# A change to a kernel

A Trainium2 kernel in Tile for eight cores. Each change is traced through the code before it is run; then its result is given, and at the end why.

## The inputs

From the reference program:

~~~python
D_MODEL = 1024
BATCH = 1
SEQ = 1024
DEPTH = 1
CHUNK = 64
N_META = 16
N_SB_HEADS = 8
SB_HEAD_DIM = 64
SB_WIDTH = N_SB_HEADS * SB_HEAD_DIM
CONV_CHANNELS = 512
CONV_KERNEL = 31
MIX_WIDTH = SB_WIDTH + CONV_CHANNELS
IN_COLS = 3 * SB_WIDTH + 2 * CONV_CHANNELS
D_FF = ((8 * D_MODEL // 3 + 255) // 256) * 256
QUERY_BLOCK = 128
EPS = 1e-6
kernel_name = "hybrid_stickbreak_conformer_conv_block"
_drawn_inputs = setup_float32
def setup_float32(seed: int = 0) -> dict:
    key = jax.random.key(0)
    ks = jax.random.split(key, 16)
    f32 = jnp.float32
    nrm = lambda k, shape, s: jax.random.normal(k, shape, f32) * s
    return {
        "x": jax.random.normal(ks[0], (BATCH, SEQ, D_MODEL), f32),
        "meta_tokens": nrm(ks[1], (N_META, D_MODEL), 1.0),
        "mix_norm_g": 1.0 + nrm(ks[2], (DEPTH, D_MODEL), 0.02),
        "w_in": nrm(ks[3], (DEPTH, D_MODEL, IN_COLS), D_MODEL ** -0.5),
        "conv_dw_w": nrm(ks[4], (DEPTH, CONV_KERNEL, CONV_CHANNELS), CONV_KERNEL ** -0.5),
        "conv_dw_b": nrm(ks[5], (DEPTH, CONV_CHANNELS), 0.02),
        "conv_ln_g": 1.0 + nrm(ks[6], (DEPTH, CONV_CHANNELS), 0.02),
        "conv_ln_b": nrm(ks[7], (DEPTH, CONV_CHANNELS), 0.02),
        "w_out": nrm(ks[8], (DEPTH, MIX_WIDTH, D_MODEL), MIX_WIDTH ** -0.5),
        "ffn_norm_g": 1.0 + nrm(ks[9], (DEPTH, D_MODEL), 0.02),
        "w_gate": nrm(ks[10], (DEPTH, D_MODEL, D_FF), D_MODEL ** -0.5),
        "w_up": nrm(ks[11], (DEPTH, D_MODEL, D_FF), D_MODEL ** -0.5),
        "w_down": nrm(ks[12], (DEPTH, D_FF, D_MODEL), D_FF ** -0.5),
        "final_norm_g": 1.0 + nrm(ks[13], (D_MODEL,), 0.02),
    }
def setup_float32(seed=0):
    import zlib
    import numpy as np
    out = dict(_drawn_inputs(seed))
    spreads = {}
    factors = {'mix_norm_g': 4.137,
     'conv_dw_b': 3.813,
     'conv_ln_g': 15.863,
     'conv_ln_b': 36.056,
     'ffn_norm_g': 4.37,
     'final_norm_g': 20.543}
    for name, (base, spread) in spreads.items():
        noise = np.random.default_rng([zlib.crc32(name.encode()), seed]).standard_normal(out[name].shape)
        drawn = base * np.exp(spread * noise) if base else spread * noise
        out[name] = __import__('jax').numpy.asarray(drawn.astype(out[name].dtype))
    for name, factor in factors.items():
        out[name] = (out[name] * factor).astype(out[name].dtype)
    return out
def setup_inputs():
    return {k: jnp.asarray(v).astype(jnp.bfloat16) for k, v in setup_float32(0).items()}
~~~

## The kernel

This version passes the check below. Lines that stand in the diff are not repeated here, as marked.

~~~python
import concourse.bass as bass
import concourse.tile as tile
from concourse import mybir
from concourse.kernels.custom_comms.mesh import (
    tile_mesh_allgather_device,
    tile_mesh_alltoall_device,
)
BF = mybir.dt.bfloat16
F32 = mybir.dt.float32
AF = mybir.ActivationFunctionType
OP = mybir.AluOpType
GROUPS = [list(range(8))]
EPS = 1e-6
D = 1024
KT = 8
NT = 1040
FF = 2816
NEG = -1.0e30
# ... lines 19 to 24 stand in the diff
def kernel(tc, ins, outs):
    nc = tc.nc
# ... lines 27 to 378 stand in the diff
~~~

## The check

Each version is built for the chip and then run in the instruction-level simulator with its race detector on. The run must end, and the outputs must be finite and agree with the reference within bounds. A version can fail by a data race, a semaphore race, a deadlock, NaN or inf, wrong values, a read of memory that it has not written, or a refusal by the build. The simulator fills memory that was never written with NaN and refuses most reads of bytes that still belong to an earlier tile. Tile gives a tile its slot at its first write; tiles of one tag take their slots in the order in which the code first writes them, while other ready work may be reordered; a deadlock over slots is found when the kernel is built.

## Change 1, to the kernel above

~~~diff
--- before.py
+++ after.py
@@ -19,6 +19,7 @@
 def input_shard_spec():
     ax = ("core_a", "core_b", "hbm")
     return {
+        "x": (None, ax, None),
         "conv_dw_w": (None, None, ax),
         "conv_dw_b": (None, ax),
     }
@@ -27,352 +28,414 @@
     out = outs[0]
     x = ins["x"][0]
     meta = ins["meta_tokens"]
-    pid = nc.sync.partition_id()
-    pid_a = nc.scalar.partition_id()
     SZ = 190 * 1024
     with tc.sbuf_pool(name="s", bufs=1) as sp:
-        WG, WU, WO, WD = 0, 45056, 90112, 106496
-        R2 = WD + 45056
+        WG, WU, WD, WO = 0, 45056, 90112, 135168
+        R2 = WO + 16384
         class Region:
-            def __init__(self, base):
-                self.at = base
-            def tile(self, shape, dt, name, bufs=1):
+            def __init__(self, base, end):
+                self.at, self.end = base, end
+            def size(self, shape, dt):
                 n = 1
                 for k in shape[1:]:
                     n *= k
                 n *= 4 if dt == F32 else 2
-                n = -(-n // 32) * 32
-                t = sp.tile(shape, dt, name=name, offset=self.at, bufs=bufs)
-                self.at += n * bufs
-                assert self.at <= SZ, (name, self.at)
+                return -(-n // 32) * 32
+            def tile(self, shape, dt, name):
+                n = self.size(shape, dt)
+                t = sp.tile(shape, dt, name=name, offset=self.at, bufs=1)
+                self.at += n
+                assert self.at <= self.end, (name, self.at)
                 return t
             def ring(self, shape, dt, name, bufs):
-                n = 1
-                for k in shape[1:]:
-                    n *= k
-                n *= 4 if dt == F32 else 2
-                n = -(-n // 32) * 32
+                n = self.size(shape, dt)
                 base = self.at
                 self.at += n * bufs
-                assert self.at <= SZ, (name, self.at)
+                assert self.at <= self.end, (name, self.at)
                 cnt = [0]
                 def get():
                     i = cnt[0]
                     cnt[0] += 1
                     return sp.tile(shape, dt, name=f"{name}_{i}", offset=base + (i % bufs) * n)
                 return get
-        C = Region(R2)
+        C = Region(R2, SZ)
+        xown = C.tile([128, D], BF, "xown")
         ident = C.tile([128, 128], BF, "ident")
+        ones = C.tile([128, 1], BF, "ones")
         mhalf = C.tile([128, 1], F32, "mhalf")
-        mixed = C.tile([128, 8, 128], BF, "mixed")
-        xown = C.tile([128, D], BF, "xown")
-        gfb = C.tile([128, D], BF, "gfb")
-        lngf = C.tile([128, 8], F32, "lngf")
-        lnbf = C.tile([128, 8], F32, "lnbf")
+        scr = C.tile([128, 2], F32, "scr")
+        gfb = C.tile([128, 8], BF, "gfb")
+        gf = C.tile([128, 8], F32, "gf")
+        lng = C.tile([128, 4], BF, "lng")
+        lnb = C.tile([128, 4], BF, "lnb")
+        lngf = C.tile([128, 4], F32, "lngf")
+        lnbf = C.tile([128, 4], F32, "lnbf")
+        gm = C.tile([128, KT], BF, "gm")
+        glb = C.tile([128, D], BF, "glb")
+        apk = C.tile([128, 8, 128], BF, "apk")
+        cmx = C.tile([128, 4, 128], BF, "cmx")
         R3 = C.at
-        A = Region(R3)
-        B = Region(WD)
+        B = Region(R3, SZ)
+        A = Region(WD, WD + 45056)
+        hmA = B.tile([128, 4, 128], BF, "hmA")
+        hmB = B.tile([128, 4, 128], BF, "hmB")
+        hallA = B.tile([128, 8, 4, 128], BF, "hallA")
+        hallB = B.tile([128, 8, 4, 128], BF, "hallB")
         win = B.tile([128, KT, 5, 64], BF, "win")
-        xring = B.ring([128, D], BF, "xt", 5)
-        hnT = B.tile([128, KT, NT], BF, "hnT")
-        jring = B.ring([128, D], BF, "junk", 2)
-        xsring = B.ring([128, D], BF, "xs", 2)
-        cpay = B.tile([64, 8, 128], BF, "cpay")
-        assert B.at <= R2, B.at
-        qT = A.tile([64, NT], BF, "qT")
+        hmeta = B.tile([128, KT, 16], BF, "hmeta")
+        sgring = B.ring([64, 512], F32, "sg", 2)
+        mt = B.tile([16, D], BF, "mt")
+        mxs = B.tile([16, D], BF, "mxs")
+        print("proj end", B.at, SZ, flush=True)
+        junk = sp.tile([128, D], BF, name="junk", offset=WD + 32000)
+        xs = sp.tile([128, D], BF, name="xs", offset=WD + 34048)
+        qT = A.tile([64, D], BF, "qT")
         kT = A.tile([64, NT], BF, "kT")
         vsb = A.tile([128, 9, 64], BF, "vsb")
         U = A.tile([128, 15 + NT // 2], BF, "U")
         sw = A.tile([128, 16, 2, 64], BF, "sw")
-        omring = A.ring([128, NT + 1], F32, "om", 2)
-        wring = A.ring([128, NT], BF, "w", 2)
-        wTring = A.ring([128, 9, 128], BF, "wT", 2)
-        apay = A.tile([64, 8, 128], BF, "apay")
-        crecv = A.tile([64, 8, 128], BF, "crecv")
-        sgring = A.ring([64, 256], F32, "sg", 2)
-        ssr = A.ring([128, 1], F32, "ssq", 3)
-        ss2r = A.ring([128, 1], F32, "ss2", 3)
-        rsr = A.ring([128, 1], F32, "rs", 3)
         mask = A.tile([128, 128], BF, "mask")
         i2 = A.tile([128, 64], BF, "i2")
         dw = A.tile([31, 2, 64], BF, "dw")
         w2 = A.tile([128, 32], BF, "w2")
         dwb = A.tile([128, 1], BF, "dwb")
         dwbf = A.tile([128, 1], F32, "dwbf")
-        gm = A.tile([128, KT], BF, "gm")
-        gmf = A.tile([128, KT], F32, "gmf")
-        lng = A.tile([128, 8], BF, "lng")
-        lnb = A.tile([128, 8], BF, "lnb")
+        sm = A.tile([128, 8], F32, "sm")
+        sm2 = A.tile([128, 8], F32, "sm2")
         st6 = A.tile([128, 6], F32, "st6")
-        mv = A.tile([128, 2], F32, "mv")
-        ve = A.tile([128, 1], F32, "ve")
-        lr = A.tile([128, 1], F32, "lr")
+        mv = A.tile([128, 4], F32, "mv")
+        omring = A.ring([128, NT + 1], F32, "om", 2)
+        wring = A.ring([128, NT], BF, "w", 2)
+        wTring = A.ring([128, 9, 128], BF, "wT", 2)
+        apay = A.tile([64, 8, 128], BF, "apay")
+        cpay = A.tile([64, 8, 128], BF, "cpay")
+        crecv = A.tile([64, 8, 128], BF, "crecv")
         cn = A.tile([128, 512], BF, "cn")
-        print("att end", A.at, flush=True)
-        toff = lambda t: 0 if t == 0 else 16 + (t - 1) * 128
-        tlen = lambda t: 16 if t == 0 else 128
+        ysg = A.tile([128, 4, 128], BF, "ysg")
+        yv = A.tile([128, 4, 128], BF, "yv")
+        print("att end", A.at, WD + 45056, flush=True)
+        wo = sp.tile([128, KT, D], BF, name="wo", offset=WO)
+        wg = sp.tile([128, KT, FF], BF, name="wg", offset=WG)
+        wu = sp.tile([128, KT, FF], BF, name="wu", offset=WU)
+        chunks = [(i * 512, min(512, FF - i * 512)) for i in range(6)]
         with tc.psum_pool(name="pa", bufs=2) as pp:
-            xt = {}
-            def load_x(t):
-                xt[t] = xring()
-                if t == 0:
-                    nc.sync.dma_start(out=xt[t][:16, :], in_=meta[:, :])
-                else:
-                    nc.sync.dma_start(out=xt[t][:], in_=x[(t - 1) * 128 : t * 128, :])
+            nc.sync.dma_start(out=xown[:], in_=x[:, :])
+            nc.scalar.dma_start(out=mt[:], in_=meta[:, :])
+            nc.scalar.dma_start(out=gm[:], in_=ins["mix_norm_g"][0].rearrange("(kt p) -> p kt", p=128), allow_slow_non_contiguous=True)
+            pid = nc.sync.partition_id()
             win_src = ins["w_in"][0].rearrange("(kt p) (f e) -> p kt f e", p=128, f=5)
-            load_x(0)
-            load_x(1)
-            load_x(2)
-            for kt in range(KT):
-                nc.scalar.dma_start(out=win[:, kt], in_=win_src[:, kt, :, bass.ds(pid_a * 64, 64)])
-            for t in range(3, 9):
-                load_x(t)
+            for f in range(5):
+                nc.sync.dma_start(out=win[:, :, f], in_=win_src[:, :, f, bass.ds(pid * 64, 64)])
+            nc.vector.memset(scr[:], 0.0)
+            nc.vector.memset(mhalf[:], -0.5)
+            nc.vector.memset(ones[:], 1.0)
+            nc.vector.memset(mask[:], 0.0)
+            nc.vector.memset(w2[:], 0.0)
+            nc.vector.memset(U[:, 0:15], 0.0)
+            nc.scalar.activation(scr[:, 1:2], scr[:, 0:1], AF.Sigmoid)
             nc.gpsimd.memset(ident[:], 1.0)
             nc.gpsimd.affine_select(ident[:], ident[:], pattern=[[1, 128]], compare_op=OP.is_equal, fill=0.0, base=0, channel_multiplier=-1)
-            nc.vector.memset(mhalf[:], -0.5)
-            nc.gpsimd.dma_start(out=gm[:], in_=ins["mix_norm_g"][0].rearrange("(kt p) -> p kt", p=128), allow_slow_non_contiguous=True)
-            nc.vector.tensor_copy(gmf[:], gm[:])
+            for k in range(2):
+                nc.gpsimd.dma_start(out=dw[:, k], in_=ins["conv_dw_w"][0])
+            nc.gpsimd.affine_select(mask[:], mask[:], pattern=[[-1, 128]], compare_op=OP.is_gt, fill=NEG, base=0, channel_multiplier=1)
+            def rstd(dst, tmp, src, n):
+                nc.gpsimd.tensor_scalar(tmp, src, EPS, None, op0=OP.add)
+                nc.gpsimd.tensor_tensor(out=dst, in0=tmp, in1=mhalf[:n], op=OP.pow)
+            nc.scalar.activation(junk[:], xown[:], AF.Square, scale=1.0 / 32.0, accum_out=sm[:, 0:1])
+            rstd(sm[:, 2:3], sm[:, 1:2], sm[:, 0:1], 128)
+            hp = pp.tile([128, KT, 128], BF, name="hp", tag="tp", bufs=1)
+            for half, dst in enumerate((hmA, hmB)):
+                s = slice(half * 512, half * 512 + 512)
+                nc.vector.tensor_scalar(xs[:, s], xown[:, s], sm[:, 2:3], None, op0=OP.mult)
+                for kt in range(half * 4, half * 4 + 4):
+                    nc.tensor.transpose(hp[:, kt], xs[:, kt * 128 : (kt + 1) * 128], ident[:])
+                nc.vector.tensor_copy(dst[:], hp[:, half * 4 : half * 4 + 4])
+            nc.vector.memset(wo[:, 0, 0:1], 0.0)
+            with tc.collective(replica_groups=GROUPS, shared_outs=[hallA[:], hallB[:]], sems=2) as cc:
+                s0, s1 = cc.sems
+                cc.remote_dma_broadcast_einops(hallA[:].rearrange("p r k t -> p r (k t)"), hmA[:].rearrange("p k t -> p (k t)"), remote_sem=s0, repeat="R p f -> S p R f")
+                cc.remote_dma_broadcast_einops(hallB[:].rearrange("p r k t -> p r (k t)"), hmB[:].rearrange("p k t -> p (k t)"), remote_sem=s1, repeat="R p f -> S p R f")
+                cc.wait_inc(s0, 16, acquire=[hallA[:]])
+                cc.wait_inc(s1, 16, acquire=[hallB[:]])
+            nc.scalar.activation(junk[:16], mt[:], AF.Square, scale=1.0 / 32.0, accum_out=sm2[:16, 0:1])
+            rstd(sm2[:16, 2:3], sm2[:16, 1:2], sm2[:16, 0:1], 16)
+            nc.vector.tensor_scalar(mxs[:], mt[:], sm2[:16, 2:3], None, op0=OP.mult)
+            mp = pp.tile([128, KT, 16], BF, name="mp", tag="av", bufs=1)
             for kt in range(KT):
-                nc.vector.tensor_scalar(win[:, kt], win[:, kt], gmf[:, kt : kt + 1], None, op0=OP.mult)
-            nc.vector.memset(U[:, 0:15], 0.0)
-            nc.vector.memset(w2[:], 0.0)
-            nc.vector.memset(mask[:], 0.0)
-            def late_constants():
-                nc.gpsimd.affine_select(mask[:], mask[:], pattern=[[-1, 128]], compare_op=OP.is_gt, fill=NEG, base=0, channel_multiplier=1)
-                for k in range(2):
-                    nc.gpsimd.dma_start(out=dw[:, k], in_=ins["conv_dw_w"][0])
-                dwb_src = ins["conv_dw_b"][0].rearrange("(c o) -> c o", o=1)
-                nc.gpsimd.dma_start(out=dwb[0:64], in_=dwb_src, allow_slow_non_contiguous=True)
-                nc.gpsimd.dma_start(out=dwb[64:128], in_=dwb_src, allow_slow_non_contiguous=True)
-                nc.gpsimd.dma_start(out=lng[64:128], in_=ins["conv_ln_g"][0].rearrange("(r c) -> c r", c=64), allow_slow_non_contiguous=True)
-                nc.gpsimd.dma_start(out=lnb[64:128], in_=ins["conv_ln_b"][0].rearrange("(r c) -> c r", c=64), allow_slow_non_contiguous=True)
-                nc.vector.tensor_copy(dwbf[:], dwb[:])
-                nc.vector.tensor_copy(lngf[64:128], lng[64:128])
-                nc.vector.tensor_copy(lnbf[64:128], lnb[64:128])
-                nc.vector.tensor_copy(i2[0:64], ident[0:64, 0:64])
-                nc.vector.tensor_copy(i2[64:128], ident[64:128, 64:128])
-                wt = pp.tile([128, 32], BF, name="wt", tag="av", bufs=1)
-                nc.tensor.transpose(wt[:, 0:31], dw[:].rearrange("j a c -> j (a c)"), ident[0:31, 0:31])
-                nc.vector.tensor_copy(w2[0:64, 1:32], wt[0:64, 0:31])
-                nc.vector.tensor_copy(w2[64:128, 0:31], wt[64:128, 0:31])
-                for p2 in range(2):
-                    st = 1 - p2
-                    w2v = w2[:].rearrange("p (d two) -> p d two", two=2)[:, :, st : st + 1]
-                    nc.gpsimd.tensor_tensor(
-                        out=sw[:, :, p2, :],
-                        in0=i2[:].unsqueeze(1).broadcast_to([128, 16, 64]),
-                        in1=w2v.broadcast_to([128, 16, 64]),
-                        op=OP.mult,
-                    )
-            def norm_tile(t):
-                n = tlen(t)
-                junk, ssq, ss2, rs, xs = jring(), ssr(), ss2r(), rsr(), xsring()
-                nc.scalar.activation(junk[:n], xt[t][:n], AF.Square, scale=1.0 / 32.0, accum_out=ssq[:n])
-                nc.gpsimd.tensor_scalar(ss2[:n], ssq[:n], EPS, None, op0=OP.add)
-                nc.gpsimd.tensor_tensor(out=rs[:n], in0=ss2[:n], in1=mhalf[:n], op=OP.pow)
-                nc.vector.tensor_scalar(xs[:n], xt[t][:n], rs[:n], None, op0=OP.mult)
-                tp = pp.tile([128, KT, 128], BF, name="tp", tag="tp", bufs=2)
-                for kt in range(KT):
-                    nc.tensor.transpose(tp[:, kt, :n], xs[:n, kt * 128 : (kt + 1) * 128], ident[:n, :n])
-                if t % 2 == 0:
-                    nc.vector.tensor_copy(hnT[:, :, toff(t) : toff(t) + n], tp[:, :, :n])
-                else:
-                    nc.scalar.copy(hnT[:, :, toff(t) : toff(t) + n], tp[:, :, :n])
-            def project(o, n, tiles):
-                qk = pp.tile([128, 512], F32, name="qk", tag="mm", bufs=2)
-                for kt in range(KT):
-                    nc.tensor.matmul(qk[:, :n], lhsT=win[:, kt, 0:2].rearrange("p a b -> p (a b)"), rhs=hnT[:, kt, o : o + n], start=kt == 0, stop=kt == KT - 1)
-                nc.scalar.copy(qT[:, o : o + n], qk[0:64, :n])
-                nc.vector.tensor_copy(kT[:, o : o + n], qk[64:128, :n])
-                vp = pp.tile([128, 2, 64], F32, name="vp", tag="av", bufs=1)
-                for j, t in enumerate(tiles):
-                    m = tlen(t)
-                    for kt in range(KT):
-                        nc.tensor.matmul(vp[:m, j], lhsT=hnT[:, kt, toff(t) : toff(t) + m], rhs=win[:, kt, 2], start=kt == 0, stop=kt == KT - 1)
-                if tiles[0] == 0:
-                    for j, t in enumerate(tiles):
-                        m = tlen(t)
-                        nc.vector.tensor_copy(vsb[:m, t], vp[:m, j])
-                else:
-                    nc.vector.tensor_copy(vsb[:, tiles[0] : tiles[0] + len(tiles)], vp[:, : len(tiles)])
-            def project_conv(o, n):
-                cc = pp.tile([128, 512], F32, name="cc", tag="mm", bufs=2)
-                for kt in range(KT):
-                    nc.tensor.matmul(cc[:, :n], lhsT=win[:, kt, 3:5].rearrange("p a b -> p (a b)"), rhs=hnT[:, kt, o : o + n], start=kt == 0, stop=kt == KT - 1)
+                nc.tensor.transpose(mp[:, kt], mxs[:, kt * 128 : (kt + 1) * 128], ident[:16, :16])
+            nc.vector.tensor_copy(hmeta[:], mp[:])
+            for f in range(5):
+                nc.vector.tensor_tensor(out=win[:, :, f], in0=win[:, :, f], in1=gm[:].unsqueeze(2).broadcast_to([128, KT, 64]), op=OP.mult)
+            wos = ins["w_out"][0].rearrange("(kt p) n -> p kt n", p=128)
+            for kt in (4, 5, 6, 7, 0, 1, 2, 3):
+                nc.sync.dma_start(out=wo[:, kt], in_=wos[:, kt])
+            wgs = ins["w_gate"][0].rearrange("(kt p) n -> p kt n", p=128)
+            wus = ins["w_up"][0].rearrange("(kt p) n -> p kt n", p=128)
+            wlist = []
+            for (o, n) in chunks:
+                for dst, src in ((wg, wgs), (wu, wus)):
+                    for k in range(0, KT, 2):
+                        wlist.append((dst[:, k : k + 2, o : o + n], src[:, k : k + 2, o : o + n]))
+            wpos = [0]
+            def weights(upto):
+                for d, s in wlist[wpos[0] : upto]:
+                    nc.sync.dma_start(out=d, in_=s)
+                wpos[0] = max(wpos[0], upto)
+            weights(18)
+            dwb_src = ins["conv_dw_b"][0].rearrange("(c o) -> c o", o=1)
+            nc.gpsimd.dma_start(out=dwb[0:64], in_=dwb_src, allow_slow_non_contiguous=True)
+            nc.gpsimd.dma_start(out=dwb[64:128], in_=dwb_src, allow_slow_non_contiguous=True)
+            nc.vector.tensor_copy(i2[0:64], ident[0:64, 0:64])
+            nc.vector.tensor_copy(i2[64:128], ident[64:128, 64:128])
+            wt = pp.tile([128, 32], BF, name="wt", tag="av", bufs=1)
+            nc.tensor.transpose(wt[:, 0:31], dw[:].rearrange("j a c -> j (a c)"), ident[0:31, 0:31])
+            nc.vector.tensor_copy(w2[0:64, 1:32], wt[0:64, 0:31])
+            nc.vector.tensor_copy(w2[64:128, 0:31], wt[64:128, 0:31])
+            for p2 in range(2):
+                st = 1 - p2
+                w2v = w2[:].rearrange("p (d two) -> p d two", two=2)[:, :, st : st + 1]
+                nc.gpsimd.tensor_tensor(
+                    out=sw[:, :, p2, :],
+                    in0=i2[:].unsqueeze(1).broadcast_to([128, 16, 64]),
+                    in1=w2v.broadcast_to([128, 16, 64]),
+                    op=OP.mult,
+                )
+            nc.vector.tensor_copy(dwbf[:], dwb[:])
+            nc.gpsimd.dma_start(out=lng[:], in_=ins["conv_ln_g"][0].rearrange("(j p) -> p j", p=128), allow_slow_non_contiguous=True)
+            nc.gpsimd.dma_start(out=lnb[:], in_=ins["conv_ln_b"][0].rearrange("(j p) -> p j", p=128), allow_slow_non_contiguous=True)
+            nc.gpsimd.dma_start(out=gfb[:], in_=ins["ffn_norm_g"][0].rearrange("(kt p) -> p kt", p=128), allow_slow_non_contiguous=True)
+            nc.gpsimd.dma_start(out=glb[:], in_=ins["final_norm_g"].rearrange("(o n) -> o n", o=1).broadcast_to([128, D]))
+            def hseg(kt, g):
+                src = hallA if kt < 4 else hallB
+                return src[:, 4 * g : 4 * g + 4, kt % 4, :]
+            def htile(kt, r):
+                src = hallA if kt < 4 else hallB
+                return src[:, r, kt % 4, :]
+            def wcol(kt, f):
+                return win[:, kt, f : f + 2].rearrange("p a b -> p (a b)")
+            mq = pp.tile([128, 3, 64], F32, name="mq", tag="av", bufs=1)
+            for kt in range(KT):
+                nc.tensor.matmul(mq[:, 0, 0:16], lhsT=wcol(kt, 0), rhs=hmeta[:, kt], start=kt == 0, stop=kt == KT - 1)
+            for kt in range(KT):
+                nc.tensor.matmul(mq[:16, 1, :], lhsT=hmeta[:, kt], rhs=win[:, kt, 2], start=kt == 0, stop=kt == KT - 1)
+            for kt in range(KT):
+                nc.tensor.matmul(mq[:, 2, 0:16], lhsT=wcol(kt, 3), rhs=hmeta[:, kt], start=kt == 0, stop=kt == KT - 1)
+            nc.vector.tensor_copy(kT[:, 0:16], mq[64:128, 0, 0:16])
+            nc.vector.tensor_copy(vsb[:16, 0], mq[:16, 1, :])
+            def gate(src, n, s0):
                 sg = sgring()
-                nc.scalar.activation(sg[:, :n], cc[64:128, :n], AF.Sigmoid)
-                h = o // 2
+                nc.scalar.activation(sg[:, :n], src[64:128], AF.Sigmoid)
                 for p in range(2):
                     nc.vector.tensor_tensor(
-                        out=U[p * 64 : (p + 1) * 64, 15 + h : 15 + h + n // 2],
-                        in0=cc[0:64, :n].rearrange("c (s two) -> c s two", two=2)[:, :, p],
+                        out=U[p * 64 : (p + 1) * 64, 15 + s0 : 15 + s0 + n // 2],
+                        in0=src[0:64].rearrange("c (s two) -> c s two", two=2)[:, :, p],
                         in1=sg[:, :n].rearrange("c (s two) -> c s two", two=2)[:, :, p],
                         op=OP.mult,
                     )
-            def attend(i):
+            gate(mq[:, 2, 0:16], 16, 0)
+            qk = [pp.tile([128, 512], F32, name=f"qk{g}", tag="mm", bufs=4) for g in range(2)]
+            for kh in range(2):
+                for g in range(2):
+                    for kt in range(kh * 4, kh * 4 + 4):
+                        nc.tensor.matmul(qk[g][:], lhsT=wcol(kt, 0), rhs=hseg(kt, g), start=kt == 0, stop=kt == KT - 1)
+            for g in (1, 0):
+                nc.vector.tensor_copy(kT[:, 16 + 512 * g : 528 + 512 * g], qk[g][64:128])
+                nc.scalar.copy(qT[:, 512 * g : 512 * g + 512], qk[g][0:64])
+            def project_v():
+                vp = pp.tile([128, 8, 64], F32, name="vp", tag="mm", bufs=4)
+                for r in range(8):
+                    for kt in range(KT):
+                        nc.tensor.matmul(vp[:, r], lhsT=htile(kt, r), rhs=win[:, kt, 2], start=kt == 0, stop=kt == KT - 1)
+                nc.scalar.copy(vsb[:, 1:9], vp[:])
+            def project_conv(g):
+                cc_ = pp.tile([128, 512], F32, name="cc", tag="mm", bufs=4)
+                for kt in range(KT):
+                    nc.tensor.matmul(cc_[:], lhsT=wcol(kt, 3), rhs=hseg(kt, g), start=kt == 0, stop=kt == KT - 1)
+                gate(cc_[:], 512, 8 + 256 * g)
+            st = {}
+            def scores(i):
                 W = 144 + 128 * i
                 nch = -(-W // 512)
                 om = omring()
+                st[i] = om
                 cb = [W * c // nch for c in range(nch + 1)]
                 nc.gpsimd.memset(om[:, W : W + 1], 1.0)
                 for c in reversed(range(nch)):
                     a, b = cb[c], cb[c + 1]
-                    z = pp.tile([128, 512], F32, name="z", tag="z", bufs=3)
+                    z = pp.tile([128, 512], F32, name="z", tag="z", bufs=2)
                     last = c == nch - 1
-                    nc.tensor.matmul(z[:, : b - a], lhsT=qT[:, 16 + 128 * i : 144 + 128 * i], rhs=kT[:, a:b], start=True, stop=not last)
+                    nc.tensor.matmul(z[:, : b - a], lhsT=qT[:, 128 * i : 128 + 128 * i], rhs=kT[:, a:b], start=True, stop=not last)
                     if last:
                         nc.tensor.matmul(z[:, b - a - 128 : b - a], lhsT=ident[:], rhs=mask[:], start=False, stop=True)
                     nc.scalar.activation(om[:, a:b], z[:, : b - a], AF.Sigmoid, scale=-0.125)
+            def sticks(i):
+                W = 144 + 128 * i
+                om = st[i]
                 omr = om[:, 0:W][:, ::-1]
                 nc.vector.tensor_tensor_scan(out=omr, data0=omr, data1=omr, initial=1.0, op0=OP.mult, op1=OP.bypass)
                 w = wring()
+                st[i] = w
                 nc.vector.tensor_tensor(out=w[:, :W], in0=om[:, 1 : W + 1], in1=om[:, 0:W], op=OP.subtract)
-                tp = pp.tile([128, KT, 128], BF, name="tpw", tag="tp", bufs=2)
+            def values(i):
+                w = st[i]
+                tp = pp.tile([128, KT, 128], BF, name="tpw", tag="tp", bufs=1)
                 for j in range(i + 1):
                     nc.tensor.transpose(tp[:, j], w[:, 16 + 128 * j : 144 + 128 * j], ident[:])
                 wT = wTring()
                 nc.scalar.copy(wT[:, 0 : i + 1], tp[:, 0 : i + 1])
                 tm = pp.tile([16, 128], BF, name="tm", tag="av", bufs=1)
                 nc.tensor.transpose(tm[:], w[:, 0:16], ident[:])
-                nc.scalar.copy(wT[:16, 8], tm[:])
+                nc.vector.tensor_copy(wT[:16, 8], tm[:])
                 av = pp.tile([64, 128], F32, name="av", tag="av", bufs=1)
                 for j in range(i + 1):
                     nc.tensor.matmul(av[:], lhsT=vsb[:, j + 1], rhs=wT[:, j], start=j == 0, stop=False)
                 nc.tensor.matmul(av[:], lhsT=vsb[:16, 0], rhs=wT[:16, 8], start=False, stop=True)
                 nc.scalar.copy(apay[:, i], av[:])
-            norm_tile(0)
-            norm_tile(1)
-            norm_tile(2)
-            project(0, 144, [0, 1])
-            late_constants()
-            norm_tile(3)
-            project(144, 256, [2, 3])
-            attend(0)
-            norm_tile(4)
-            norm_tile(5)
-            project(400, 256, [4, 5])
-            project_conv(0, 144)
-            attend(1)
-            attend(2)
-            norm_tile(6)
-            norm_tile(7)
-            project(656, 256, [6, 7])
-            project_conv(144, 256)
-            attend(3)
-            norm_tile(8)
-            project(912, 128, [8])
-            project_conv(400, 256)
-            attend(4)
-            project_conv(656, 256)
-            project_conv(912, 128)
-            cv = pp.tile([128, 512], F32, name="cv", tag="mm", bufs=2)
-            for d in range(16):
-                nc.tensor.matmul(cv[:], lhsT=sw[:, d].rearrange("p a b -> p (a b)"), rhs=U[:, d + 8 : d + 8 + 512], start=d == 0, stop=d == 15)
-            for p in range(2):
-                nc.scalar.activation(
-                    cpay[:].rearrange("c r (s two) -> c (r s) two", two=2)[:, :, p],
-                    cv[p * 64 : (p + 1) * 64],
-                    AF.Identity,
-                    bias=dwbf[p * 64 : (p + 1) * 64],
-                )
-            tile_mesh_alltoall_device(tc, crecv[:], cpay[:], replica_groups=GROUPS)
-            attend(5)
-            attend(6)
-            attend(7)
-            ct = pp.tile([128, 512], BF, name="ct", tag="mm", bufs=2)
-            for c in range(8):
-                nc.tensor.transpose(ct[:, c * 64 : (c + 1) * 64], crecv[:, c], ident[0:64, 0:64])
-            nc.vector.bn_stats(st6[:], ct[:])
-            nc.vector.bn_aggr(mv[:], st6[:])
-            nc.gpsimd.tensor_scalar(ve[:], mv[:, 1:2], EPS, None, op0=OP.add)
-            nc.gpsimd.tensor_tensor(out=lr[:], in0=ve[:], in1=mhalf[:], op=OP.pow)
-            nc.vector.tensor_scalar(cn[:], ct[:], mv[:, 0:1], lr[:], op0=OP.subtract, op1=OP.mult)
-            ctb = pp.tile([128, 8, 128], BF, name="ctb", tag="mm", bufs=2)
-            for c in range(8):
-                nc.tensor.transpose(ctb[64:128, c], cn[:, c * 64 : (c + 1) * 64], ident[:])
-            for c in range(8):
-                nc.scalar.activation(mixed[64:128, c], ctb[64:128, c], AF.Silu, scale=lngf[64:128, c : c + 1], bias=lnbf[64:128, c : c + 1])
-            tile_mesh_alltoall_device(tc, mixed[0:64], apay[:], replica_groups=GROUPS)
-            wo = sp.tile([128, KT, D], BF, name="wo", offset=WO)
-            wout = ins["w_out"][0]
-            for hlf in range(2):
-                src = wout[hlf * 512 : (hlf + 1) * 512].rearrange("(c d) n -> d c n", d=64)
-                for c in range(0, 8, 4):
-                    nc.sync.dma_start(out=wo[hlf * 64 : hlf * 64 + 64, c : c + 4], in_=src[:, c : c + 4])
-            nc.sync.dma_start(out=xown[:], in_=x[bass.ds(pid * 128, 128), :])
-            nc.sync.dma_start(out=gfb[:], in_=ins["ffn_norm_g"][0:1, :].broadcast_to([128, D]))
-            wg = sp.tile([128, KT, FF], BF, name="wg", offset=WG)
-            wu = sp.tile([128, KT, FF], BF, name="wu", offset=WU)
-            wgs = ins["w_gate"][0].rearrange("(kt p) n -> p kt n", p=128)
-            wus = ins["w_up"][0].rearrange("(kt p) n -> p kt n", p=128)
-            chunks = [(i * 512, min(512, FF - i * 512)) for i in range(6)]
-            for (o, n) in chunks:
-                for k in range(0, KT, 2):
-                    nc.sync.dma_start(out=wg[:, k : k + 2, o : o + n], in_=wgs[:, k : k + 2, o : o + n])
-                    nc.sync.dma_start(out=wu[:, k : k + 2, o : o + n], in_=wus[:, k : k + 2, o : o + n])
-        F = Region(R3)
+            def conv():
+                cv = pp.tile([128, 512], F32, name="cv", tag="mm", bufs=4)
+                for d in range(16):
+                    nc.tensor.matmul(cv[:], lhsT=sw[:, d].rearrange("p a b -> p (a b)"), rhs=U[:, d + 8 : d + 8 + 512], start=d == 0, stop=d == 15)
+                for p in range(2):
+                    nc.scalar.activation(
+                        cpay[:].rearrange("c r (s two) -> c (r s) two", two=2)[:, :, p],
+                        cv[p * 64 : (p + 1) * 64],
+                        AF.Identity,
+                        bias=dwbf[p * 64 : (p + 1) * 64],
+                    )
+                tile_mesh_alltoall_device(tc, crecv[:], cpay[:], replica_groups=GROUPS)
+            def conv_norm():
+                ct = pp.tile([128, 512], BF, name="ct", tag="mm", bufs=4)
+                for c in range(8):
+                    nc.tensor.transpose(ct[:, c * 64 : (c + 1) * 64], crecv[:, c], ident[0:64, 0:64])
+                nc.vector.bn_stats(st6[:], ct[:])
+                nc.vector.bn_aggr(mv[:, 0:2], st6[:])
+                rstd(mv[:, 3:4], mv[:, 2:3], mv[:, 1:2], 128)
+                nc.vector.tensor_scalar(cn[:], ct[:], mv[:, 0:1], mv[:, 3:4], op0=OP.subtract, op1=OP.mult)
+            def conv_silu():
+                ctb = pp.tile([128, 4, 128], BF, name="ctb", tag="mm", bufs=4)
+                for j in range(4):
+                    nc.tensor.transpose(ctb[:, j], cn[:, j * 128 : (j + 1) * 128], ident[:])
+                for j in range(4):
+                    nc.scalar.activation(ysg[:, j], ctb[:, j], AF.Sigmoid, scale=lngf[:, j : j + 1], bias=lnbf[:, j : j + 1])
+                    nc.vector.tensor_scalar(yv[:, j], ctb[:, j], lngf[:, j : j + 1], lnbf[:, j : j + 1], op0=OP.mult, op1=OP.add)
+                nc.vector.tensor_tensor(out=cmx[:], in0=yv[:], in1=ysg[:], op=OP.mult)
+            scores(7)
+            sticks(7)
+            project_v()
+            scores(6)
+            project_conv(0)
+            sticks(6)
+            values(7)
+            scores(5)
+            project_conv(1)
+            sticks(5)
+            values(6)
+            scores(4)
+            sticks(4)
+            conv()
+            nc.vector.tensor_copy(lngf[:], lng[:])
+            nc.vector.tensor_copy(lnbf[:], lnb[:])
+            nc.vector.tensor_copy(gf[:], gfb[:])
+            values(5)
+            scores(3)
+            sticks(3)
+            values(4)
+            scores(2)
+            sticks(2)
+            values(3)
+            conv_norm()
+            scores(1)
+            sticks(1)
+            values(2)
+            conv_silu()
+            scores(0)
+            sticks(0)
+            values(1)
+            ho = [pp.tile([128, 4, 128], F32, name=f"ho{i}", tag="mm", bufs=4) for i in range(2)]
+            for m in range(8):
+                hm = ho[m // 4][:, m % 4]
+                cs = slice(m * 128, (m + 1) * 128)
+                nc.tensor.matmul(hm, lhsT=xown[:, cs], rhs=ident[:], start=True, stop=False)
+                for j in range(4):
+                    nc.tensor.matmul(hm, lhsT=wo[:, 4 + j, cs], rhs=cmx[:, j], start=False, stop=False)
+            values(0)
+            nc.scalar.activation(scr[:, 1:2], scr[:, 0:1], AF.Silu)
+            tile_mesh_alltoall_device(tc, apk[0:64], apay[:], replica_groups=GROUPS)
+            nc.vector.tensor_copy(
+                apk[64:128].rearrange("p (j two) t -> p j two t", two=2)[:, :, 0],
+                apk[0:64].rearrange("p (j two) t -> p j two t", two=2)[:, :, 1],
+            )
+            weights(len(wlist))
+            F = Region(R3, SZ)
+            hT = F.tile([128, 8, 128], BF, "hT")
+            hTr = F.tile([128, 8, 128], BF, "hTr")
+            sq = F.tile([128, 8, 128], BF, "sq")
+            aT = F.tile([128, 22, 128], BF, "aT")
+            o_ = F.tile([128, D], BF, "o")
+            junk2 = F.tile([128, 512], BF, "junk2")
+            ms = F.tile([128, 4], F32, "ms")
+            ms3 = F.tile([128, 6], F32, "ms3")
+            slr = F.ring([128, 512], F32, "sl", 2)
+            ar = F.ring([128, 512], BF, "a", 2)
+            for m in range(8):
+                hm = ho[m // 4][:, m % 4]
+                for j in range(4):
+                    nc.tensor.matmul(hm, lhsT=wo[:, j, m * 128 : (m + 1) * 128], rhs=apk[:, 2 * j], start=False, stop=j == 3)
+                nc.vector.tensor_scalar(hT[:, m], hm, gf[:, m : m + 1], None, op0=OP.mult)
+                if m % 4 == 3:
+                    nc.scalar.activation(sq[:, m - 3 : m + 1], ho[m // 4][:], AF.Square, scale=1.0 / 32.0)
+                    nc.scalar.copy(hTr[:, m - 3 : m + 1], ho[m // 4][:])
         with tc.psum_pool(name="pb", bufs=2, reuse_waits="tile") as pp:
             wd = sp.tile([128, 22, D], BF, name="wd", offset=WD)
             wds = ins["w_down"][0].rearrange("(f p) n -> p f n", p=128)
-            for f in range(22):
-                nc.sync.dma_start(out=wd[:, f], in_=wds[:, f])
-            glb = F.tile([128, D], BF, "glb")
-            nc.sync.dma_start(out=glb[:], in_=ins["final_norm_g"].rearrange("(o n) -> o n", o=1).broadcast_to([128, D]))
-            ho = [pp.tile([128, 512], F32, name=f"ho{i}", tag="acc", bufs=2) for i in range(2)]
-            h = F.tile([128, D], F32, "h")
-            hg = F.tile([128, D], BF, "hg")
-            junk2 = F.tile([128, D], BF, "junk2")
-            ms = F.tile([128, 4], F32, "ms")
-            ms3 = F.tile([128, 6], F32, "ms3")
-            hT = F.tile([128, 8, 128], BF, "hT")
-            aT = F.tile([128, 22, 128], BF, "aT")
-            o_ = F.tile([128, D], BF, "o")
-            slr = F.ring([128, 512], F32, "sl", 2)
-            ar = F.ring([128, 512], BF, "a", 2)
             for i in range(2):
                 s = slice(i * 512, (i + 1) * 512)
-                for c in range(8):
-                    nc.tensor.matmul(ho[i][:], lhsT=mixed[:, c], rhs=wo[:, c, s], start=c == 0, stop=c == 7)
-                nc.vector.tensor_tensor(out=h[:, s], in0=ho[i][:], in1=xown[:, s], op=OP.add)
-                nc.vector.tensor_tensor(out=hg[:, s], in0=h[:, s], in1=gfb[:, s], op=OP.mult)
-                nc.scalar.activation(junk2[:, s], h[:, s], AF.Square, scale=1.0 / 32.0, accum_out=ms[:, i : i + 1])
-            nc.vector.scalar_tensor_tensor(ms[:, 2:3], in0=ms[:, 0:1], scalar=EPS, in1=ms[:, 1:2], op0=OP.add, op1=OP.add)
-            nc.gpsimd.tensor_tensor(out=ms[:, 3:4], in0=ms[:, 2:3], in1=mhalf[:], op=OP.pow)
-            r2 = ms[:, 3:4]
-            for hf in range(2):
-                tp = pp.tile([128, 4, 128], BF, name="tph", tag="tp", bufs=2)
-                for k in range(4):
-                    kt = hf * 4 + k
-                    nc.tensor.transpose(tp[:, k], hg[:, kt * 128 : (kt + 1) * 128], ident[:])
-                if hf == 0:
-                    nc.scalar.copy(hT[:, 0:4], tp[:])
-                else:
-                    nc.vector.tensor_copy(hT[:, 4:8], tp[:])
-            dn = [pp.tile([128, 512], F32, name=f"dn{i}", tag="acc", bufs=2) for i in range(2)]
-            for ci, (o, n) in enumerate(chunks):
+                for f in range(0, 22, 2):
+                    nc.sync.dma_start(out=wd[:, f : f + 2, s], in_=wds[:, f : f + 2, s])
+            ss = pp.tile([128, 1], F32, name="ss", tag="acc", bufs=2)
+            def up(ci):
+                o, n = chunks[ci]
                 g = pp.tile([128, 512], F32, name="g", tag="g", bufs=2)
                 u = pp.tile([128, 512], F32, name="u", tag="u", bufs=2)
                 for kt in range(KT):
                     nc.tensor.matmul(g[:, :n], lhsT=hT[:, kt], rhs=wg[:, kt, o : o + n], start=kt == 0, stop=kt == KT - 1)
+                if ci == 0:
+                    for m in range(8):
+                        nc.tensor.matmul(ss[:], lhsT=sq[:, m], rhs=ones[:], start=m == 0, stop=m == 7)
+                    rstd(ms[:, 3:4], ms[:, 2:3], ss[:], 128)
                 for kt in range(KT):
                     nc.tensor.matmul(u[:, :n], lhsT=hT[:, kt], rhs=wu[:, kt, o : o + n], start=kt == 0, stop=kt == KT - 1)
                 sl, a = slr(), ar()
-                nc.scalar.activation(sl[:, :n], g[:, :n], AF.Silu, scale=r2)
-                nc.vector.scalar_tensor_tensor(a[:, :n], in0=u[:, :n], scalar=r2, in1=sl[:, :n], op0=OP.mult, op1=OP.mult)
+                nc.scalar.activation(sl[:, :n], g[:, :n], AF.Silu, scale=ms[:, 3:4])
+                nc.vector.scalar_tensor_tensor(a[:, :n], in0=u[:, :n], scalar=ms[:, 3:4], in1=sl[:, :n], op0=OP.mult, op1=OP.mult)
+                return a
+            def flip(ci, a):
+                n = chunks[ci][1]
                 tp = pp.tile([128, 4, 128], BF, name="tpa", tag="tp", bufs=2)
                 nf = n // 128
                 for j in range(nf):
                     nc.tensor.transpose(tp[:, j], a[:, j * 128 : (j + 1) * 128], ident[:])
                 nc.vector.tensor_copy(aT[:, ci * 4 : ci * 4 + nf], tp[:, :nf])
+            prev = None
+            for ci in range(6):
+                a = up(ci)
+                if prev is not None:
+                    flip(ci - 1, prev)
+                prev = a
+            dn = [pp.tile([128, 512], F32, name=f"dn{i}", tag="acc", bufs=2) for i in range(2)]
             for i in range(2):
+                for m in range(4):
+                    nc.tensor.matmul(dn[i][:, m * 128 : (m + 1) * 128], lhsT=hTr[:, i * 4 + m], rhs=ident[:], start=m == 0, stop=False)
                 for f in range(22):
-                    nc.tensor.matmul(dn[i][:], lhsT=aT[:, f], rhs=wd[:, f, i * 512 : (i + 1) * 512], start=f == 0, stop=f == 21)
-                s = slice(i * 512, (i + 1) * 512)
-                nc.vector.tensor_tensor(out=h[:, s], in0=dn[i][:], in1=h[:, s], op=OP.add)
-                nc.scalar.activation(junk2[:, s], h[:, s], AF.Square, scale=1.0 / 32.0, accum_out=ms3[:, i : i + 1])
+                    if i == 0 and f == 20:
+                        flip(5, prev)
+                    nc.tensor.matmul(dn[i][:], lhsT=aT[:, f], rhs=wd[:, f, i * 512 : (i + 1) * 512], start=False, stop=f == 21)
+                nc.scalar.activation(junk2[:], dn[i][:], AF.Square, scale=1.0 / 32.0, accum_out=ms3[:, i : i + 1])
             nc.vector.scalar_tensor_tensor(ms3[:, 2:3], in0=ms3[:, 0:1], scalar=EPS, in1=ms3[:, 1:2], op0=OP.add, op1=OP.add)
             nc.gpsimd.tensor_tensor(out=ms3[:, 3:4], in0=ms3[:, 2:3], in1=mhalf[:], op=OP.pow)
-            nc.vector.scalar_tensor_tensor(o_[:], in0=h[:], scalar=ms3[:, 3:4], in1=glb[:], op0=OP.mult, op1=OP.mult)
+            for i in range(2):
+                s = slice(i * 512, (i + 1) * 512)
+                nc.vector.scalar_tensor_tensor(o_[:, s], in0=dn[i][:], scalar=ms3[:, 3:4], in1=glb[:, s], op0=OP.mult, op1=OP.mult)
             every = sp.tile([128, 8, D], BF, name="every", offset=WO)
             tile_mesh_allgather_device(tc, every[:], o_[:], "R p f -> S p R f", replica_groups=GROUPS)
             nc.sync.dma_start(out=out[0].rearrange("(r p) f -> p r f", p=128), in_=every[:])
~~~

### Trace

1. Hunks, in order.
   - `input_shard_spec` gains `x`, sharded by rows, so `x` is [128, 1024] per core.
   - The memory map moves: WD and WO swap, R2 becomes 151552, and regions C, B, A and F are re-laid.
   - The load, norm and transpose of nine tiles become a norm of the core's own 128 rows, a hand-written broadcast into `hallA`/`hallB` with two semaphores, and a separate meta path.
   - Projections use 512-column segments. Attention is split into `scores`, `sticks` and `values`, in descending order.
   - PSUM pool `pa` has tags tp 1, av 1, mm 4 and z 2. Pool `pb` has acc 2, g 2, u 2 and tp 2.
   - The output projection is transposed into `ho` in `pa`. The FFN norm becomes a matmul into PSUM tile `ss`, and the residual enters `dn` through `hTr`.

2. Does the layout fit? C holds xown 2048, ident 256, ten small tiles of 32, glb 2048, apk 2048 and cmx 1024, which is 7744 bytes, so R3 = 159296. B holds 1024+1024+8192+8192+5120+256+4096+2048+2048 = 32000, ending at 191296. The limit is 194560, so it fits by 3264 bytes. A sums to 37728 of 45056. F holds 2048*3+5632+2048+1024+64+4096+2048 = 21056, ending at 180352. `wd` is 22*1024*2 = 45056 and ends exactly at WO.

3. `junk` (WD+32000 to 34048) and `xs` (34048 to 36096) lie over parts of `cpay`, `crecv`, `cn` and `ysg`. Is either still read when those are written? The last use of `junk` is the meta Square and the last of `xs` is the transposes. `conv()` writes `cpay` much later, and Tile orders the overlap by its releases. No fault is visible here.

4. PSUM banks: `pa` uses 1+1+4+2 = 8 and `pb` uses 2+2+2+2 = 8. `hp` is 8*128*2 = 2048 bytes, one bank. Tag mm is written in the order qk0, qk1, vp, cc, cc, cv, ct, ctb, ho0, ho1; each earlier tile is read out before the slot is needed. In acc, ss and dn0 take the two slots, and dn1 waits for the read of ss. Rings of two for `om` and `w`: `sticks(7)` consumes om7 before `scores(5)` needs its slot, and `values(7)` precedes `sticks(5)`. No slot cycle appears.

5. Collective: `hmA` and `hmB` are written by `tensor_copy` before `tc.collective`, and reads of `hallA`/`hallB` follow the two `wait_inc(..., 16, acquire=...)` calls on separate semaphores. The body of the collective helper is not printed, so the increment per broadcast cannot be counted. Nothing printed contradicts it.

6. Indices. `hseg(kt, 1)` covers ranks 4 to 7 with 128 tokens each, 512 columns, going to kT 528:1040. `scores(7)` has W = 1040 and three chunks; the last starts at 693, so the mask covers 912 to 1040. `scores(0)` has W = 144, one chunk. In `conv`, d = 15 reads U 23:535, and U has 535 columns. Channel block j of `cmx` meets `wo[:, 4 + j]`, rows 512+128j. `apk[:, 2 * j]` holds heads 2j and 2j+1 on the two partition halves, matching rows 128j of w_out. These agree.

7. The `mq` tile runs three groups in one bank, each with its own start. Does a later start harm an earlier one? Each group is finished before the next starts, and a start clears bits, not data. The values stay readable.

8. The same question for `ho`: four column blocks share one 2 KiB bank. For m = 0, `lhsT=xown[:, cs] ... start=True, stop=False` opens a group and four `wo[:, 4 + j]` matmuls add to it. Then m = 1 issues `start=True` in the same bank and the same four quadrants. The Trainium skill's PSUM page states that a starting matmul clears the written bits of the whole bank on the quadrants it touches. Block 0's bits are now clear, although its sums remain. m = 2 and m = 3 repeat this.

9. After the attention all-to-all, the second loop adds `wo[:, j]` with `start=False`. For m = 0, j = 0 the bits are clear, so the result overwrites: the residual x and the conv contribution vanish. The same holds for m = 1, 2, 4, 5 and 6. Only m = 3 and m = 7, the last starters of their banks, keep theirs. The h columns are therefore wrong in six of eight blocks, a large finite error. By contrast `dn` uses `start=m == 0`, so later blocks overwrite clear bits once and then accumulate correctly.

10. `rstd` must be checked at each call. Its first line is `nc.gpsimd.tensor_scalar(tmp, src, EPS, None, op0=OP.add)`. The calls with `sm[:, 0:1]`, `sm2[:16, 0:1]` and `mv[:, 1:2]` read SBUF tiles in region A. The call in `up(0)` is `rstd(ms[:, 3:4], ms[:, 2:3], ss[:], 128)`, and `ss = pp.tile([128, 1], F32, name="ss", tag="acc", bufs=2)` comes from `tc.psum_pool(name="pb", ...)`. So GpSimd is given a PSUM source.

11. Could something reroute it? The engine is named explicitly as `nc.gpsimd`, not chosen by Tile, and no copy of `ss` to SBUF stands between the matmul and the call. The Trainium skill's PSUM page says GpSimd has no PSUM port and that the verifier rejects any GpSimd operation with a PSUM operand. The old code took the sums with `accum_out=ms[...]`, in SBUF, so this operand is new.

12. Remaining places. VectorE operations with two tensors have at most one PSUM input: `gate` pairs PSUM with `sg`, `a` pairs `u` with `sl`, and `o_` pairs `dn` with `glb`. The transposes write BF tiles from BF inputs. `every` over `wo` is written after the last `wo` matmul. Nothing further is found.

13. Ranking: the PSUM operand on GpSimd in step 10 is certain and is met while the kernel is being built, before any value is computed. The cleared written bits of step 9 would give wrong values on every schedule if the kernel ran on a chip. The forecast is a refusal by the build over `ss[:]` in `rstd`, with wrong values as the alternative if that operand were let through.

Verdict before the run: the build refuses it (chance of passing: 3 in 100).

### Result

The version was refused by the build.

~~~text
ValueError: I-870 (InstTensorScalarPtr): ins[0], tensor 'ss_851', is in PSUM, which the Pool engine (nc.gpsimd) cannot read or write, and the compiler refuses it. Issue this instruction on nc.vector or nc.scalar, or give it a tensor in SBUF
~~~

## Trying a fix

Step 10 found it: I-870's `ins[0]`, `ss_851`, is `ss[:]`, given to `nc.gpsimd.tensor_scalar` by `rstd` in `up(0)`. The epsilon add must move to VectorE; the power can stay. Steps 8 and 9 found a second fault in `ho`: only each bank's first block may start.

~~~diff
--- before.py
+++ after.py
@@ -356,5 +356,5 @@
                 hm = ho[m // 4][:, m % 4]
                 cs = slice(m * 128, (m + 1) * 128)
-                nc.tensor.matmul(hm, lhsT=xown[:, cs], rhs=ident[:], start=True, stop=False)
+                nc.tensor.matmul(hm, lhsT=xown[:, cs], rhs=ident[:], start=m % 4 == 0, stop=False)
                 for j in range(4):
                     nc.tensor.matmul(hm, lhsT=wo[:, 4 + j, cs], rhs=cmx[:, j], start=False, stop=False)
@@ -403,5 +403,6 @@
                     for m in range(8):
                         nc.tensor.matmul(ss[:], lhsT=sq[:, m], rhs=ones[:], start=m == 0, stop=m == 7)
-                    rstd(ms[:, 3:4], ms[:, 2:3], ss[:], 128)
+                    nc.vector.tensor_scalar(ms[:, 2:3], ss[:], EPS, None, op0=OP.add)
+                    nc.gpsimd.tensor_tensor(out=ms[:, 3:4], in0=ms[:, 2:3], in1=mhalf[:], op=OP.pow)
                 for kt in range(KT):
                     nc.tensor.matmul(u[:, :n], lhsT=hT[:, kt], rhs=wu[:, kt, o : o + n], start=kt == 0, stop=kt == KT - 1)
~~~

VectorE can read `ss`, and GpSimd then sees only SBUF operands. In each `ho` bank the starts at m = 0 and 4 clear all bits; the other three blocks overwrite clear columns once and then accumulate, as in `dn`. No space or PSUM slot is added. The remaining risk is the hand-written broadcast, whose counts and races the refused build never exercised, and rounding of the residual in `hTr`. Chance of passing: 77 in 100.

The patched version stopped with an error in the simulator.

~~~text
concourse.bass_interp.WorkerFailure: Worker process crashed during simulation: 1 (exit code 1), 2 (exit code 1), 3 (exit code 1), 4 (exit code 1), 5 (exit code 1), 6 (exit code 1), 7 (exit code 1), 8 (exit code 1)
Worker 1 raised RuntimeError: I-785: start=False matmul into ho0_681 outside an open accumulation group in that PSUM bank (none started, already stopped, or the data belongs to another group): missing start=True?
(The other workers' errors are in this exception's `raised`, and on stderr.)
~~~

### A second try, on top of the first

The PSUM operand of the first try is past the build; its `ho` patch fell short. The message names I-785 in `ho0_681`, a `start=False` matmul outside an open group. Numbers follow creation: from `ho0_681` and `ho1`, the first loop's 40 matmuls end at 722, so I-785 is in the second loop. The first try gave each bank one start, at m = 0 or 4, but left `stop=j == 3` for every m. Block 0's fourth `apk` matmul therefore stops the bank's only group, and m = 1, j = 0 is likely the matmul refused. `dn` has one start and one stop per bank. A repair can stop only at m = 3 and 7, and read the four blocks after that. This keeps the early residual and conv sums.

~~~diff
--- before.py
+++ after.py
@@ -381,7 +381,8 @@
                 hm = ho[m // 4][:, m % 4]
                 for j in range(4):
-                    nc.tensor.matmul(hm, lhsT=wo[:, j, m * 128 : (m + 1) * 128], rhs=apk[:, 2 * j], start=False, stop=j == 3)
-                nc.vector.tensor_scalar(hT[:, m], hm, gf[:, m : m + 1], None, op0=OP.mult)
+                    nc.tensor.matmul(hm, lhsT=wo[:, j, m * 128 : (m + 1) * 128], rhs=apk[:, 2 * j], start=False, stop=j == 3 and m % 4 == 3)
                 if m % 4 == 3:
+                    for q in range(m - 3, m + 1):
+                        nc.vector.tensor_scalar(hT[:, q], ho[m // 4][:, q % 4], gf[:, q : q + 1], None, op0=OP.mult)
                     nc.scalar.activation(sq[:, m - 3 : m + 1], ho[m // 4][:], AF.Square, scale=1.0 / 32.0)
                     nc.scalar.copy(hTr[:, m - 3 : m + 1], ho[m // 4][:])
~~~

Each `ho` bank now has one start and one stop, so all its `start=False` matmuls fall inside the open group. The eight `hT` writes stay, four per bank, and read only finished sums. No tile or slot is added. The risk left is a bookkeeping of groups finer than a bank, or a fault in the later code: `dn` opens its group in four column blocks as well, and output values are still unchecked. Chance of passing: 82 in 100.

The patched version passed the check.

The run confirms the patched version within bounds in the simulator; it was not run on a chip. The two tries together cure both faults: the first removes the PSUM operand and the extra starts. The moved `stop` satisfies the checker's group rule and changes no value on a chip. The first try's "must move to VectorE" is too strict: the first message also allows `nc.scalar` or a tensor in SBUF. The second try also places the `hT` copies of a bank's first three blocks after its last matmul. No run tested the moved `stop` without the moved copies, so the need for the moved copies is not proven, nor that m = 1, j = 0 was the refused matmul. No other printed place needs mending.

## Why change 1 failed

One rule decides the refusal, and a second one the fault behind it. GpSimd cannot access PSUM, which the first message and the Trainium skill's PSUM page both state. Before the change the sums came through `accum_out=ms[:, i : i + 1]` in SBUF, and `nc.vector` added them. `rstd` stays legal for its other three callers, which pass SBUF tiles.

The second rule is that four blocks in one bank share one accumulation group when their sums stay open together. By the same page a start clears the written bits of the whole bank on the quadrants it touches, so a later start makes an earlier block overwrite its partial sum. One start per bank lets each block overwrite clear columns once and then add.

The simulator also counts the group as closed after a stop, and refuses a later `start=False` matmul there. On trn2 a stop has no observable effect, by that page, so placing it last serves the check, while the single start mends the values. Before the change each `ho` tile was one 512-column output with one start and one stop.

On a chip. The build refuses this version, so no program exists and nothing reaches a chip.

The trace in hindsight. The forecast was right. Steps 10 and 11 decided it: the call in `up(0)` was separated from the three SBUF calls and the engine was seen to be fixed.

One detail of step 1 is wrong, though the verdict does not rest on it: `R2` does not become 151552, since it was already 106496 + 45056 = 151552 before the change. The space sums of step 2 recount to 7744, 32000, 37728 and 21056 bytes.

The second fault, in steps 8 and 9, follows from the written bits. The build stopped first, so the wrong values they foresee were never run. Those steps did not weigh the `stop=j == 3` of each block, which the simulator's group rule turned into an obstacle once the extra starts were gone. The patched version has one start and one stop in each `ho` bank.

Step 5 left the broadcast count open for want of the helper's body. For a push with `repeat=`, each of eight senders adds 2, which makes the 16 waited for; the patched version passed with those waits unchanged.

To carry over. When a reduction is moved from `accum_out` in SBUF to a matmul into PSUM, follow the new PSUM tile through every helper that reads it, and check the engine named inside. A helper with `nc.gpsimd` that is legal for its SBUF callers is refused for a PSUM one. Where several column blocks of one bank stay open together on the same quadrants, give them one start, on the first matmul. The one stop, on the last, is what the simulator's group rule asks for.
